# A change to a kernel

A Trainium2 kernel in Tile. Each change is traced through the code before it is run; then its result is given, and at the end why.

## The inputs

From the reference program:

~~~python
D_MODEL = 1024
BATCH = 1
SEQ = 256
DEPTH = 1
EPS = 1e-6
A_GROUPS = 8
A_GROUP_DIM = D_MODEL // A_GROUPS
A_WIDTH = A_GROUPS * A_GROUP_DIM
CHUNK = 128
B_HEADS = 8
B_HEAD_DIM = D_MODEL // 16
B_V_DIM = 2 * B_HEAD_DIM
QK_WIDTH = B_HEADS * 2 * B_HEAD_DIM
B_WIDTH = B_HEADS * B_V_DIM
Q_BLOCK = 128
IN_COLS = 2 * A_WIDTH + 2 * QK_WIDTH + B_WIDTH
N_GROUPS = 4
EXPERTS_PER_GROUP = 8
N_EXPERTS = N_GROUPS * EXPERTS_PER_GROUP
TOP_K = 2
D_EXPERT = D_MODEL // 4
MOE_BLOCK = 128
DEPTH_2 = 2
GRID_W = 64
CTX_LEN = 256
HEAD_DIM = 64
ATTN_W = D_MODEL // 2
N_Q_HEADS = ATTN_W // HEAD_DIM
N_KV_HEADS = N_Q_HEADS // 4
Q_PER_KV = N_Q_HEADS // N_KV_HEADS
KV_W = N_KV_HEADS * HEAD_DIM
POOL_W = D_MODEL // 4
POOL_WINDOWS = (2, 4, 8, 16)
N_POOL_GROUPS = len(POOL_WINDOWS)
POOL_GROUP_W = POOL_W // N_POOL_GROUPS
FFT_W = D_MODEL // 4
N_FFT_GROUPS = 4
FFT_GROUP_W = FFT_W // N_FFT_GROUPS
MIX_W = ATTN_W + POOL_W + FFT_W
IN_W = ATTN_W + 2 * KV_W + POOL_W + FFT_W
def setup_inputs(seed=0):
    out = dict(first_inputs(seed))
    for name, value in second_inputs(seed + 1).items():
        if name != "x":
            out[name + "_2"] = value
    return out
def setup_inputs(seed=0):
    import zlib
    import numpy as np
    out = dict(_drawn_inputs(seed))
    spreads = {}
    factors = {'v_norm_g': 14.325,
     'b_s': 8.96,
     'q_norm_g': 4.628,
     'k_norm_g': 3.259,
     'lambda_k1': 8.0,
     'lambda_q2': 8.0,
     'sub_norm_g': 12.29,
     'b_gate': 3.435,
     'b_rg': 31.397,
     'b_re': 17.588,
     'ctx_2': 4.879,
     'ada_b_2': 18.107,
     'q_gain_2': 40.918,
     'k_gain_2': 37.606,
     'pool_scale_2': 28.456,
     'norm2_g': 3.868,
     'c_ctx_2': 3.094,
     'ffn1_w_gu_2': 3.885,
     'ffn1_w_down_2': 3.96,
     'fft_w_2': 3.798,
     'ffn2_w_gu_2': 3.929,
     'ffn2_w_down_2': 3.912}
    for name, (base, spread) in spreads.items():
        noise = np.random.default_rng([zlib.crc32(name.encode()), seed]).standard_normal(out[name].shape)
        drawn = base * np.exp(spread * noise) if base else spread * noise
        out[name] = __import__('jax').numpy.asarray(drawn.astype(out[name].dtype))
    for name, factor in factors.items():
        out[name] = (out[name] * factor).astype(out[name].dtype)
    return out
~~~

## The kernel

This version passes the check below. Parts that the changes do not touch are left out, as marked.

~~~python
from itertools import chain
import concourse.bass as bass
import concourse.tile as tile
from concourse import mybir
F32 = mybir.dt.float32
F32R = mybir.dt.float32r
I32 = mybir.dt.int32
U32 = mybir.dt.uint32
AF = mybir.ActivationFunctionType
OP = mybir.AluOpType
AX = mybir.AxisListType
PSUM = bass.MemoryType.PSUM
DRAM = bass.MemoryType.DRAM
EPS = 1e-6
CAP = 32
EPG = 256 // CAP
NEG = -1e30
R1 = .2
RM = 0
RA = .65
TCARGS = {"schedule_with_timeline_sim": True}
KD = 3
ORD = 1
NF = 1
NA = 3
R2 = .34
R3 = 0
EB = 3
AB = 2
CUT = (0,3,5,8,11)
LAG = 1
HALF = 1
TG = ("tr",)*4
AH = 1
ME = 3
MA = 4
MP = 2
MC = 2
W1 = (4,4,4)
class Builder:
    def __init__(self, tc, A):
        self.tc, self.nc, self.A = tc, tc.nc, A
        self.side, self.mods = [], {}
        self.rate, self.credit, self.done = 0, 0, 0
        self.gate, self.tanh, self.part, self.turn_ = None, False, {}, 0
        self.K, self.rawn, self.goal = None, 0, 72
    def t(self, pool, shape, dt, tag, bufs=1):
        return pool.tile(list(shape), dt, tag=tag, bufs=bufs, name=tag)
    def dbg(self, name, ap):
        if "dbg_" + name in self.A:
            self.nc.gpsimd.dma_start(self.A["dbg_" + name], ap)
    def mm(self, shape, tag="mm"):
        n = 1
        for d in shape[1:]:
            n *= d
        p = self.ps.tile([128, 512], F32, tag=tag, bufs=self.PB[tag], name=tag)
        v = p[: shape[0], :n]
        if len(shape) == 3:
            v = v.rearrange("p (a b) -> p a b", a=shape[1])
        elif len(shape) == 4:
            v = v.rearrange("p (a b c) -> p a b c", a=shape[1], b=shape[2])
        return v
    def W(self, name, idx, cols=1024):
        self.credit += self.rate
        if self.credit >= 1:
            self.pump(int(self.credit))
            self.credit -= int(self.credit)
        hi = self.t(self.wp, [128, 1024], F32R, "whi", self.HB[0])
        lo = self.t(self.wp, [128, 1024], F32R, "wlo", self.HB[1])
        raw = self.raw()
        src = raw[:, :cols]
        self.nc.sync.dma_start(src, self.A[name][idx])
        self.nc.scalar.activation(out=hi[:, :cols], in_=src, func=AF.Copy)
        self.nc.vector.tensor_tensor(out=lo[:, :cols], in0=src, in1=hi[:, :cols].bitcast(F32), op=OP.subtract)
        return hi, lo
    def raw(self):
        self.rawn += 1
        if self.K is not None and self.rawn % 2:
            return self.t(self.K, [128, 1024], F32, "rawk", 4)
        return self.t(self.wp, [128, 1024], F32, "raw", self.RAW)
    def pump(self, n):
        while self.side and n > 0:
            try:
                next(self.side[0])
                n -= 1
                self.done += 1
            except StopIteration:
                self.side.pop(0)
    def need(self, L, third):
        n = max(72 * L + 24 * third, self.done)
        self.pump(n + -n % 4 - self.done)
    def split(self, src, hi, lo):
        self.nc.scalar.activation(out=hi, in_=src, func=AF.Copy)
        self.nc.vector.tensor_tensor(out=lo, in0=src, in1=hi.bitcast(F32), op=OP.subtract)
    def mm3(self, p, L, R, first, last):
        (lh, ll), (rh, rl) = L, R
        mm = self.nc.tensor.matmul
        mm(p, lh, rh, start=first, stop=False)
        mm(p, lh, rl, start=False, stop=False)
        mm(p, ll, rh, start=False, stop=last)
    def tr(self, out, in_):
        k = in_.shape[0]
        self.nc.tensor.transpose(out, in_, self.ident[:k, :k])
    def rsqrt_mean(self, ss, n, count, more=None, scaled=True):
        nc = self.nc
        v = self.t(self.sm, [128, n], F32, f"rsv{n}", 2 if n < 16 else 1)
        y = self.t(self.sm, [128, n], F32, f"rsy{n}", 4 if n == 1 else 2)
        h = self.t(self.sm, [128, n], F32, f"rsh{n}", 2 if n < 16 else 1)
        if more is None:
            nc.vector.tensor_scalar(out=v, in0=ss, scalar1=1.0 / count, scalar2=EPS, op0=OP.mult, op1=OP.add)
        else:
            nc.vector.tensor_scalar(out=v, in0=ss, scalar1=more, scalar2=1.0 / count, op0=OP.add, op1=OP.mult)
        nc.vector.tensor_scalar(out=y.bitcast(I32), in0=v.bitcast(I32), scalar1=-0.5, scalar2=float(0x5F3759DF), op0=OP.mult, op1=OP.add)
        for k, c in enumerate((3.0, 12.0, 768.0)):
            if n == 1:
                nc.vector.tensor_scalar(out=h, in0=y, scalar1=y, scalar2=v, op0=OP.mult, op1=OP.mult)
            else:
                nc.vector.tensor_tensor(out=h, in0=y, in1=y, op=OP.mult)
                nc.vector.tensor_tensor(out=h, in0=h, in1=v, op=OP.mult)
            if k == 2 and scaled:
                nc.vector.tensor_scalar(out=y, in0=y, scalar1=-(2.0 ** -13), scalar2=None, op0=OP.mult)
            nc.vector.scalar_tensor_tensor(out=y, in0=h, scalar=-c, in1=y, op0=OP.add, op1=OP.mult)
        return y
    def row_norm(self, x, i, g=None, use=None):
        nc = self.nc
        D = x.shape[2]
        ss = self.t(self.sm, [128, 1], F32, "ss", 4)
        j = self.t(self.xsp, [128, D], F32, *self.xst)
        part = self.part.pop((id(x), i), None)
        k = slice(0 if part is None else 512, D)
        nc.scalar.activation(out=j[:, k], in_=x[:, i, k], func=AF.Square, accum_out=ss)
        r = self.rsqrt_mean(ss, 1, D, part, g is not None)
        if g is None:
            nc.vector.tensor_scalar(out=j, in0=x[:, i, :], scalar1=r, scalar2=-(2.0 ** -13), op0=OP.mult, op1=OP.mult)
        else:
            for k in (slice(0, D),) if use is None else (slice(0, D // 2), slice(D // 2, D)):
                nc.vector.scalar_tensor_tensor(out=j[:, k], in0=x[:, i, k], scalar=r, in1=g[:, k], op0=OP.mult, op1=OP.mult)
                if use is not None:
                    use(j, k)
        return j
    def half(self, x, i):
        nc = self.nc
        if not HALF:
            return
        ss = self.part[id(x), i] = self.t(self.sm, [128, 1], F32, "ssp", 4)
        j = self.t(self.xsp, [128, 512], F32, "hft", 1)
        nc.scalar.activation(out=j, in_=x[:, i, 0:512], func=AF.Square, accum_out=ss)
        nc.vector.tensor_scalar(out=ss, in0=ss, scalar1=1024 * EPS, scalar2=None, op0=OP.add)
    def norm_hT(self, *a):
        for _ in self.norm_steps(*a):
            pass
    def norm_steps(self, x, gcol, scol, hh, hl, tags=None, ahead=AH):
        tags = tags or TG
        nc = self.nc
        xs = [self.row_norm(x, i) for i in range(2)]
        yield
        ps = {}
        def turn(kps):
            for kp in kps:
                ps[kp] = self.mm([128, 2, 256], tags[kp])
            for i in range(2):
                for kp in kps:
                    for kk in range(2):
                        kt = 2 * kp + kk
                        self.tr(ps[kp][:, kk, i * 128 : i * 128 + 128], xs[i][:, kt * 128 : kt * 128 + 128])
        for kp in range(4):
            if kp % ahead == 0:
                turn(range(kp, kp + ahead))
            p = ps[kp]
            s = (slice(None), slice(2 * kp, 2 * kp + 2))
            if scol is None:
                for kk in range(2):
                    kt = 2 * kp + kk
                    g = gcol[:, kt : kt + 1]
                    h, l = hh[:, kt], hl[:, kt]
                    nc.scalar.activation(out=h, in_=p[:, kk, :], func=AF.Copy, scale=g)
                    nc.vector.scalar_tensor_tensor(out=l, in0=p[:, kk, :], scalar=g, in1=h.bitcast(F32), op0=OP.mult, op1=OP.subtract)
                continue
# ... lines 179 to 187 left out
    def load(self, pool, name, shape, tag, dt=F32, idx=None, bufs=1):
        t = self.t(pool, shape, dt, tag, bufs)
        src = self.A[name] if idx is None else self.A[name][idx]
        self.nc.gpsimd.dma_start(t, src)
        return t
    def load_bc(self, pool, name, n, tag, idx=None, bufs=1):
        t = self.t(pool, [128, n], F32, tag, bufs)
        src = self.A[name] if idx is None else self.A[name][idx]
        self.nc.gpsimd.dma_start(t, src.partition_broadcast(128))
        return t
    def build(self, parts=None):
        tc, nc, A = self.tc, self.nc, self.A
        self.PB = {"mm": 3, "at": 2, "tr": 2, "ada": 1}
        with tc.tile_pool(name="glob", bufs=1) as G, \
             tc.tile_pool(name="psum", bufs=1, space=PSUM) as ps, \
             tc.tile_pool(name="dram", bufs=1, space=DRAM) as dr:
# ... lines 204 to 210 left out
            self.x = x
            self.side = [self.ada(0), self.ada(1)]
            with tc.tile_pool(name="keep", bufs=1, reuse_waits="tile") as K:
                self.K = K
# ... lines 215 to 218 left out
                keep = self.dr.tile([256, 1024], F32, tag="keep", bufs=1, name="keep")
# ... lines 220 to 222 left out
            with tc.tile_pool(name="ctxp", bufs=1, reuse_waits="tile") as C:
# ... lines 224 to 226 left out
    def proj_tok(self, name, blk0, hh, hl, ncol, tts, evac):
        kper = 1024 // ncol
        ps = [self.mm([128, ncol]) for _ in tts]
        for b in range(8 // kper):
            wh, wl = self.W(name, blk0 + b)
            for tt, p in zip(tts, ps):
                ts = slice(tt * 128, tt * 128 + 128)
                for k in range(kper):
                    kt = b * kper + k
                    c = slice(k * ncol, k * ncol + ncol)
                    self.mm3(p, (hh[:, kt, ts], hl[:, kt, ts]), (wh[:, c], wl[:, c]), kt == 0, kt == 7)
        for tt, p in zip(tts, ps):
            evac(tt, p)
    def proj_T(self, p, wb, c, act, kts=range(8)):
        for kt in kts:
            wh, wl = wb[kt // 4]
            s = slice((kt % 4) * 256 + c * 128, (kt % 4) * 256 + c * 128 + 128)
            self.mm3(p, (wh[:, s], wl[:, s]), act(kt), kt == 0, kt == 7)
    def block1(self):
        tc, nc, A = self.tc, self.nc, self.A
        x = self.x
        with tc.tile_pool(name="b1", bufs=1, reuse_waits="tile") as P:
# ... lines 249 to 263 left out
            class Normed:
                def __init__(n, blk0, n_grp, name, tl):
                    n.blk0, n.n_grp, n.tl = blk0, n_grp, tl
                    n.ss = self.t(P, [128, 2, 2, n_grp], F32, "ss_" + name)
                def proj(n, c):
                    def ev(tt, p):
                        nc.scalar.activation(out=n.tl[tt][:, c * 512 : c * 512 + 512], in_=p, func=AF.Copy)
                        j = self.t(P, [128, 512], F32, "hft", 1)
                        nc.scalar.activation(out=j, in_=p, func=AF.Square)
                        nc.vector.tensor_reduce(out=n.ss[:, tt, c], in_=j.rearrange("p (g d) -> p g d", g=n.n_grp), axis=AX.X, op=OP.add)
                    self.proj_tok("w_in", n.blk0 + 4 * c, hh, hl, 512, (0, 1), ev)
                def norm(n):
                    g = n.n_grp
                    r = self.rsqrt_mean(n.ss.rearrange("p a b c -> p (a b c)"), 4 * g, 512 // g)
                    r = r.rearrange("p (a b) -> p a b", a=2)
                    for tt in range(2):
                        v = n.tl[tt].rearrange("p (g d) -> p g d", g=2 * g)
                        nc.vector.tensor_tensor(out=v, in0=v, in1=r[:, tt][:, :, None].to_broadcast([128, 2 * g, 512 // g]), op=OP.mult)
            def wide():
                t = self.t(self.K, [128, 2, 1024], F32, "A8", 4)
                return [t[:, tt] for tt in range(2)]
# ... lines 285 to 292 left out
            def gated(g, pu):
                z = self.mm([128, 2, 128], "tr")
                for tt in range(2):
                    nc.tensor.matmul(z[:, tt], va[tt][:, g * 128 : g * 128 + 128], ws[:, g], start=True, stop=True)
                tz = self.t(P, [128, 2, 128], F32, "tz", 2)
                nc.vector.scalar_tensor_tensor(out=tz, in0=z, scalar=vg[:, g : g + 1], in1=bs[:, g][:, None, :].to_broadcast([128, 2, 128]), op0=OP.mult, op1=OP.add)
                ty = tz.rearrange("p a b -> p (a b)")
                nc.vector.tensor_tensor(out=ty, in0=ty, in1=pu, op=OP.mult)
                self.split(ty, yaT[:, 0, g], yaT[:, 1, g])
# ... lines 302 to 326 left out
            def headT(tl, gcol, tag):
                o = self.t(self.K, [128, 8, 256], F32, "A8", 4)
                for tt in range(2):
                    for h4 in range(2):
                        p = self.mm([128, 4, 128], "tr")
                        for h in range(4):
                            c = (h4 * 4 + h) * 128
                            self.tr(p[:, h], tl[tt][:, c : c + 128])
                        nc.vector.tensor_scalar(out=o[:, h4 * 4 : h4 * 4 + 4, tt * 128 : tt * 128 + 128], in0=p, scalar1=gcol, scalar2=None, op0=OP.mult)
                return o
# ... lines 337 to 345 left out
                def ev(tt, p, c=c):
                    nc.scalar.activation(out=vb[:, tt, c * 512 : c * 512 + 512], in_=p, func=AF.Copy)
# ... lines 348 to 409 left out
            def gate(br, d2, put):
                wg = [self.W("w_gate", br * 8 + 2 * d2 + b) for b in range(2)]
                for c in range(2):
                    d = 2 * d2 + c
                    pg = self.mm([128, 256])
                    self.proj_T(pg, wg, c, hact)
                    nc.scalar.activation(out=put(d), in_=pg, func=AF.Tanh, scale=0.5, bias=bg[:, br * 8 + d : br * 8 + d + 1])
                    yield
            def up(br, d2, yT, gts, done):
                wu = [self.W("w_up", br * 8 + 2 * d2 + b) for b in range(2)]
                for c in range(2):
                    d = 2 * d2 + c
                    pu = self.mm([128, 256])
                    self.proj_T(pu, wu, c, lambda kt: (yT[:, 0, kt], yT[:, 1, kt]))
                    done(d, gts[d], pu)
                    yield
            def merge():
                gts = {}
                def put(d):
                    gts[d] = self.t(P, [128, 256], F32, "gt", 2)
                    return gts[d]
                def done(d, gt, pu):
                    nc.vector.scalar_tensor_tensor(out=mA[:, d], in0=gt, scalar=1.0, in1=pu, op0=OP.add, op1=OP.mult)
                for d2 in range(4):
# ... lines 434 to 440 left out
            def add(d, gt, pu):
                t = self.t(P, [128, 256], F32, "gt", 2)
                nc.vector.scalar_tensor_tensor(out=t, in0=gt, scalar=1.0, in1=pu, op0=OP.add, op1=OP.mult)
                nc.vector.tensor_tensor(out=t, in0=t, in1=mA[:, d], op=OP.add)
                hi, lo = mT[:, 0, d], mT[:, 1, d]
                nc.scalar.activation(out=hi, in_=t, func=AF.Copy, scale=0.5)
                nc.vector.scalar_tensor_tensor(out=lo, in0=t, scalar=0.5, in1=hi.bitcast(F32), op0=OP.mult, op1=OP.subtract)
# ... lines 448 to 464 left out
                def ev(tt, p, c=c):
                    xs = x[:, tt, c * 512 : c * 512 + 512]
                    nc.vector.tensor_tensor(out=xs, in0=p, in1=xs, op=OP.add)
                self.proj_tok("w_out", 4 * c, mT[:, 0], mT[:, 1], 512, (0, 1), ev)
        self.dbg("x1", x)
    def moe(self):
        tc, nc, A = self.tc, self.nc, self.A
        x = self.x
        with tc.tile_pool(name="moe", bufs=1, reuse_waits="tile") as P:
# ... lines 474 to 511 left out
            def s(shape, tag, dt=F32):
                return self.t(P, shape, dt, tag)
# ... lines 514 to 553 left out
            E = s([128, 2, 2, 32], "E")
            M = s([128, 2, 32], "M")
# ... lines 556 to 563 left out
            pc = self.mm([1, 32], "tr")
            nc.tensor.matmul(pc, ones[:, 0:1], M[:, 0], start=True, stop=False)
            nc.tensor.matmul(pc, ones[:, 0:1], M[:, 1], start=False, stop=True)
            mx = s([1, 1], "mx")
            nc.vector.tensor_reduce(out=mx, in_=pc, axis=AX.X, op=OP.max)
            mxi = s([1, 1], "mxi", I32)
            nc.vector.tensor_copy(mxi, mx)
# ... lines 571 to 586 left out
            nc.vector.tensor_tensor(out=sq.rearrange("p a b c -> p (a b) c"), in0=slot.rearrange("p a b -> p (a b)")[:, :, None].to_broadcast([128, 4, nq]), in1=qof[:, None, :].to_broadcast([128, 4, nq]), op=OP.subtract)
            done = [0]
            def steps(n):
                while (n is None or done[0] < n) and next(ctx_steps, self) is None:
                    done[0] += 1
            def raws(name, idx):
                out = []
                for n in idx:
                    self.turn_ += 1
                    r = self.t(self.wp, [128, 1024], F32, "araw", 5) if self.turn_ % 3 == 0 else self.raw()
                    nc.sync.dma_start(r, A[name][n])
                    out.append(r)
                return out
            def onehot(q):
# ... lines 601 to 609 left out
                for n in range(2):
                    c = slice(n * 128, n * 128 + 128)
                    p = self.mm([128, 2, 128], "tr")
                    for i in range(2):
                        self.tr(p[:, i], oh[:, i, c].bitcast(F32))
                    ohT = self.t(P, [128, 2, 128], F32R, "ohT", 4)
                    nc.scalar.activation(out=ohT, in_=p, func=AF.Copy)
                    p = self.mm([128, 1], "tr")
                    for i in range(2):
                        nc.tensor.matmul(p, wo[:, i, c], ones[:, 0:1], start=(i == 0), stop=(i == 1))
                    ws = self.t(P, [128, 1], F32, "ws", 4)
                    nc.vector.tensor_copy(ws, p)
# ... lines 622 to 624 left out
            def gather(oh, k4):
                xg = self.t(P, [128, 4, 256], F32, "xg", 5)
                for k2 in range(2):
                    p = self.mm([128, 2, 256], "tr")
                    for kk in range(2):
                        kt = 4 * k4 + 2 * k2 + kk
                        for n, (src, i) in enumerate(((h2h, 0), (h2h, 1), (h2l, 0), (h2l, 1))):
                            nc.tensor.matmul(p[:, kk], src[:, i, kt * 128 : kt * 128 + 128], oh[:, i], start=(n == 0), stop=(n == 3))
                    dst = xg[:, 2 * k2 : 2 * k2 + 2]
                    if k2:
                        nc.vector.tensor_copy(dst, p)
                    else:
                        nc.scalar.activation(out=dst, in_=p, func=AF.Copy)
                return xg
            def rows4(p, lt, wf, k, first, last):
                for j in range(4):
                    r = slice(j * CAP, j * CAP + CAP)
                    nc.tensor.matmul(p[r], lt(j), wf[j][:, k * 512 : k * 512 + 512], start=first, stop=last)
            def first(g, xg, pH, b):
                wf = raws("w13", [(4 * g + j) * 4 + b for j in range(4)])
                for k in range(2):
                    def lt(j):
                        c = (4 * g + j) % EPG * CAP
                        return xg[b // 2][:, b % 2 * 2 + k, c : c + CAP]
                    rows4(pH, lt, wf, k, b == 0 and k == 0, b == 3 and k == 1)
            def turn(pH):
                hs = self.t(P, [128, 256], F32, "hs", 2)
                nc.scalar.activation(out=hs, in_=pH[:, 0:256], func=AF.Silu)
                nc.vector.tensor_tensor(out=hs, in0=hs, in1=pH[:, 256:512], op=OP.mult)
                pt = self.mm([128, 2, 128], "tr")
                for k in range(2):
                    self.tr(pt[:, k], hs[:, k * 128 : k * 128 + 128])
                hd = self.t(P, [128, 2, 128], F32, "hd", 2)
                nc.scalar.activation(out=hd, in_=pt, func=AF.Copy)
                return hd
            def second(g, hd, c):
                wf = raws("w2", [(4 * g + j) * 2 + c for j in range(4)])
                pO = self.mm([128, 512])
                for k in range(2):
                    rows4(pO, lambda j: hd[:, k, j * CAP : j * CAP + CAP], wf, k, k == 0, k == 1)
                ohT, ws = back[g]
                oh_, ol = (self.t(P, [128, 512], F32R, n, 2) for n in ("os", "ol"))
                nc.scalar.activation(out=oh_, in_=pO, func=AF.Copy, scale=ws)
                nc.vector.scalar_tensor_tensor(out=ol, in0=pO, scalar=ws, in1=oh_.bitcast(F32), op0=OP.mult, op1=OP.subtract)
                for tt in range(2):
                    p = self.mm([128, 512], "tr")
                    nc.tensor.matmul(p, ohT[:, tt], oh_, start=True, stop=False)
                    nc.tensor.matmul(p, ohT[:, tt], ol, start=False, stop=True)
                    xs_ = x[:, tt, c * 512 : c * 512 + 512]
                    nc.vector.tensor_tensor(out=xs_, in0=p, in1=xs_, op=OP.add)
# ... lines 675 to 681 left out
            for g in range(9):
# ... lines 683 to 685 left out
                for b in range(4):
                    if g < 8:
                        first(g, xg, pH, b)
                        n += 1
                        steps(8 + 27 * n // 32)
                    if g and b == 0:
                        hd = turn(last)
                    if g and 0 < b < 3:
                        second(g - 1, hd, b - 1)
                if g % 2 and g < 7:
                    oh = onehot(g // 2 + 1)
                    xg = [gather(oh, k4) for k4 in range(2)]
            steps(None)
            cnt = nc.values_load(mxi, min_val=0, max_val=256)
            with tc.If(cnt > CAP):
# ... lines 701 to 711 left out
                with tc.For_i(0, 32) as e:
                    pgu = [self.mm([128, 256], tag) for tag in ("mm", "mm", "at", "at")]
                    for b in range(4):
                        wf = self.t(P, [128, 1024], F32, "xg", 5)
                        nc.sync.dma_start(wf, A["w13"].rearrange("(e b) p c -> e b p c", b=4)[e, b])
                        for k in range(2):
                            kt = 2 * b + k
                            for f in range(4):
                                nc.tensor.matmul(pgu[f], wf[:, k * 512 + f * 128 : k * 512 + f * 128 + 128], h2T[kt // 4][:, kt % 4], start=(kt == 0), stop=(kt == 7))
                    hf = self.t(P, [128, 2, 256], F32, "gadd")
                    for f in range(2):
                        nc.scalar.activation(out=hf[:, f], in_=pgu[f], func=AF.Silu)
                        nc.vector.tensor_tensor(out=hf[:, f], in0=hf[:, f], in1=pgu[2 + f], op=OP.mult)
                    ce = self.t(P, [128, 2, 2], F32, "ce")
                    ce1 = self.t(P, [128, 2], F32, "ce1")
                    nc.vector.tensor_scalar(out=ce, in0=eid, scalar1=ctr, scalar2=None, op0=OP.is_equal)
                    nc.vector.tensor_tensor(out=ce, in0=ce, in1=wov, op=OP.mult)
                    nc.vector.tensor_reduce(out=ce1, in_=ce, axis=AX.X, op=OP.add)
                    for c in range(2):
                        wf = self.t(P, [128, 1024], F32, "xg", 5)
                        nc.sync.dma_start(wf, A["w2"].rearrange("(e b) p c -> e b p c", b=2)[e, c])
                        for i in range(2):
                            pO = self.mm([128, 512])
                            for k in range(2):
                                nc.tensor.matmul(pO, hf[:, k, i * 128 : i * 128 + 128], wf[:, k * 512 : k * 512 + 512], start=(k == 0), stop=(k == 1))
                            xs_ = x[:, i, c * 512 : c * 512 + 512]
                            nc.vector.scalar_tensor_tensor(out=xs_, in0=pO, scalar=ce1[:, i : i + 1], in1=xs_, op0=OP.mult, op1=OP.add)
                    nc.vector.tensor_scalar(out=ctr, in0=ctr, scalar1=1.0, scalar2=None, op0=OP.add)
        self.dbg("x2", x)
    def ada_begin(self):
        nc, G = self.nc, self.G
        self.cc = self.t(G, [128, 8, 32], F32, "cc")
        nc.vector.memset(self.cc, 0.0)
        c = self.load(G, "c_cols", [128, 8, 2], "ccol")
        nc.scalar.activation(out=self.cc[:, :, 0:2], in_=c, func=AF.Silu)
        self.sel = self.load(G, "c_sel", [128, 2], "csel")
    def ada(self, L):
        nc, A, G = self.nc, self.A, self.G
        d2 = self.dr.tile([2, 3, 1024], F32, tag="ada2", bufs=2, name="ada2")
        cols = self.t(G, [128, 2, 72], F32, "acols", 2)
        if L:
            cb = [self.t(G, [128, 1024], F32, "araw", 5) for _ in range(2)]
            for a in range(2):
                nc.vector.tensor_copy(cb[a][:, 0:1], self.gate[:, 0:1])
                nc.gpsimd.dma_start(cb[a], A["c_rows"][a].partition_broadcast(128))
                nc.scalar.activation(out=cb[a], in_=cb[a], func=AF.Silu)
        self.mods[L] = cols, d2
        b = self.t(G, [128, 72], F32, "abias")
        nc.gpsimd.dma_start(b, A["ada_b"][L])
        pend = []
        for n in range(72):
            if L and n % 18 == 0:
                nc.vector.tensor_copy(cols[:, :, n : n + 18], self.gate[:, 0:36].rearrange("p (a b) -> p a b", a=2))
            raw = self.t(G, [128, 1024], F32, "araw", 5)
            if L == 0 and n >= 24 and n % 24 < 5:
                nc.vector.tensor_copy(raw[:, 0:1], (self.x[:, 0] if self.gate is None else self.gate)[:, 0:1])
            nc.sync.dma_start(raw, A["ada_w0"][n] if L == 0 else A["ada_w"][n])
            if L == 0:
                pend.append(raw)
                if n % 4 == 3:
                    self.ada_rows(cols, b, n // 4, pend)
                    pend = []
            else:
                jk = self.t(G, [128, 1024], F32, "araw", 5)
                nc.vector.scalar_tensor_tensor(out=jk, in0=raw, scalar=1.0, in1=cb[1], op0=OP.mult, op1=OP.mult, accum_out=cols[:, 1, n : n + 1])
                nc.vector.scalar_tensor_tensor(out=raw, in0=raw, scalar=1.0, in1=cb[0], op0=OP.mult, op1=OP.mult, accum_out=cols[:, 0, n : n + 1])
            if n % 24 == 23:
                t = n // 24
                k = slice(24 * t, 24 * t + 24)
                if L:
                    nc.vector.tensor_tensor(out=cols[:, :, k], in0=cols[:, :, k], in1=b[:, None, k].to_broadcast([128, 2, 24]), op=OP.add)
                k = slice(24 * t + 8, 24 * t + 16)
                nc.vector.tensor_scalar(out=cols[:, :, k], in0=cols[:, :, k], scalar1=1.0, scalar2=None, op0=OP.add)
                k = slice(24 * t + 16, 24 * t + 24)
                if t != 1:
                    nc.vector.tensor_scalar(out=cols[:, :, k], in0=cols[:, :, k], scalar1=0.5, scalar2=None, op0=OP.mult)
                p = self.mm([8, 2, 128], "ada")
                for a in range(2):
                    self.tr(p[:, a], cols[:, a, k])
                r = self.t(G, [8, 2, 128], F32, "araw", 5)
                nc.scalar.activation(out=r, in_=p, func=AF.Copy)
                for a in range(2):
                    nc.gpsimd.dma_start(d2[a, t].rearrange("(r c) -> r c", c=128), r[:, a])
            yield
        self.dbg(f"mods{L}", cols)
    def ada_rows(self, cols, b, g, wf):
        nc = self.nc
        p = self.mm([128, 512], "ada")
        for kt in range(8):
            r = slice(kt % 4 * 32, kt % 4 * 32 + 32)
            nc.tensor.matmul(p[r], self.cc[:, kt], wf[kt // 2][:, kt % 2 * 512 : kt % 2 * 512 + 512], start=kt < 4, stop=kt >= 4)
        e = self.t(self.G, [128, 512], F32, "araw", 5)
        nc.scalar.activation(out=e, in_=p, func=AF.Copy)
        q = self.mm([128, 4, 2], "ada")
        for c in range(4):
            nc.tensor.matmul(q[:, c], e[:, c * 128 : c * 128 + 128], self.sel, start=True, stop=True)
        k = slice(4 * g, 4 * g + 4)
        nc.vector.tensor_tensor(out=cols[:, :, k], in0=q.rearrange("p c a -> p a c"), in1=b[:, None, k].to_broadcast([128, 2, 4]), op=OP.add)
    def seg(self, cols, a, s):
        return cols[:, a, s * 8 : s * 8 + 8]
    def grow(self, d2, a, s):
        t = self.t(self.gp, [128, 1024], F32, "grow", self.gpb)
        self.nc.gpsimd.dma_start(t, d2[a, s // 3].partition_broadcast(128))
        return t
    def gated_add(self, p, g, x, tt, c):
        nc = self.nc
        cs = slice(c * 512, c * 512 + 512)
        t = self.t(self.gp, [128, 512], F32, "gadd", 1)
        nc.vector.tensor_tensor(out=t, in0=p, in1=g[:, cs], op=OP.mult)
        nc.vector.tensor_tensor(out=x[:, tt, cs], in0=x[:, tt, cs], in1=t, op=OP.add)
    def both(self, kt):
        return self.T[:, :, 0, kt], self.T[:, :, 1, kt]
    def one(self, h):
        return lambda kt: (self.T[:, h, 0, kt], self.T[:, h, 1, kt])
    def ffn(self, P, L, f, parts, cuts, pre="", ends=(), nb=None, ada=0):
        nc = self.nc
        gu, dn = f"gu{f}", f"dn{f}"
        nb = 5 if pre else nb or 2 * max(b - a for a, b in zip(cuts, cuts[1:])) + 2
        for streams, c0, c1 in zip(parts, cuts, cuts[1:]):
            n = 256 * len(streams)
            act = streams[0][2] if len(streams) == 1 else self.both
            hid = []
            for j in range(c0, c1):
                if pre:
                    pp = [self.mm([128, 2, 256]) for c in range(2)]
                    pgu = [[pp[c][:, w] for c in range(2)] for w in range(2)]
                else:
                    pgu = [[self.mm([128, n], tag) for c in range(2)] for tag in ("mm", "at")]
                for w in range(2):
                    for b in range(2):
                        wt = self.W(gu, (L, 22 * w + 2 * j + b))
                        for c in range(2):
                            p = pgu[w][c] if n == 256 else pgu[w][c].rearrange("p (a b) -> p a b", a=2)
                            self.proj_T(p, [wt, wt], c, act, range(4 * b, 4 * b + 4))
                for c in range(2):
                    s = self.t(P, [128, n], F32, pre + "silu", 2)
                    fh = self.t(P, [128, n], F32R, pre + "fh", nb)
                    fl = self.t(P, [128, n], F32R, pre + "fl", nb)
                    if self.tanh:
                        nc.scalar.activation(out=s, in_=pgu[0][c], func=AF.Tanh, scale=0.5)
                        nc.vector.scalar_tensor_tensor(out=s, in0=s, scalar=1.0, in1=pgu[0][c], op0=OP.add, op1=OP.mult)
                        nc.vector.tensor_tensor(out=s, in0=s, in1=pgu[1][c], op=OP.mult)
                        nc.scalar.activation(out=fh, in_=s, func=AF.Copy, scale=0.5)
                        nc.vector.scalar_tensor_tensor(out=fl, in0=s, scalar=0.5, in1=fh.bitcast(F32), op0=OP.mult, op1=OP.subtract)
                    else:
# ... lines 857 to 859 left out
                    hid.append((fh, fl))
                    if ada and len(hid) == 1:
                        self.gate = fl.bitcast(F32)
                        self.rate = ada / (6 * (c1 - c0) - 4)
                    yield
            for c in range(2):
                out = [(x, 256 * i, g, tt) for i, (x, g, _) in enumerate(streams) for tt in range(2)]
                ps = [self.mm([128, 512], tag) for tag in ("mm", "mm", "at", "at")[: len(out)]]
                for i, j in enumerate(range(c0, c1)):
                    wh, wl = self.W(dn, (L, j, c))
                    for p, (x, off, g, tt) in zip(ps, out):
                        ts = slice(off + tt * 128, off + tt * 128 + 128)
                        for k in range(2):
                            fh, fl = hid[2 * i + k]
                            s = slice(k * 512, k * 512 + 512)
                            self.mm3(p, (fh[:, ts], fl[:, ts]), (wh[:, s], wl[:, s]), i == 0 and k == 0, j == c1 - 1 and k == 1)
                for p, (x, off, g, tt) in zip(ps, out):
                    self.gated_add(p, g, x, tt, c)
                    if c1 == cuts[-1] and c == 0 and any(x is e for e in ends):
                        self.half(x, tt)
                    yield
        if ada:
            self.goal += ada
            self.pump(self.goal - self.done)
            self.rate = 0
    def mixer(self, L, mods, d2, last, side):
        nc, tc, A = self.nc, self.tc, self.A
        x, ctx = self.x, self.ctx
        T = self.T
# ... lines 889 to 891 left out
        with tc.tile_pool(name="mix", bufs=1, reuse_waits="tile") as P:
# ... lines 893 to 901 left out
            v = self.t(P, [128, 4, 128], F32, "v")
            kT = [self.t(self.G, [128, 2, 512], F32R, "araw", 5) for _ in range(2)]
            S = {}
            for nm, xx, off, a in streams:
# ... lines 906 to 911 left out
            def sumsq(p, heads, dst):
                j = self.t(P, [128, 512], F32, "e", ME)[:, : heads * 64]
                nc.scalar.activation(out=j, in_=p, func=AF.Square)
                nc.vector.tensor_reduce(out=dst, in_=j.rearrange("p (g d) -> p g d", g=heads), axis=AX.X, op=OP.add)
            def weights(blk, nb):
                return [self.W("w_in2", (L, blk + b)) for b in range(nb)]
            def proj(wb, ncol, stream, ev):
                kper = 8 // len(wb)
                nm, xx, off, a = stream
                for tt in range(2):
                    p = self.mm([128, ncol])
                    ts = slice(tt * 128, tt * 128 + 128)
                    for kt in range(8):
                        wh, wl = wb[kt // kper]
                        s = slice(kt % kper * ncol, kt % kper * ncol + ncol)
                        self.mm3(p, (T[:, a, 0, kt, ts], T[:, a, 1, kt, ts]), (wh[:, s], wl[:, s]), kt == 0, kt == 7)
                        if kt % 2:
# ... lines 929 to 931 left out
            def ev_kv(nm, vt, tt, p):
                nc.scalar.activation(out=S[nm]["k"][:, tt], in_=p[:, 0:128], func=AF.Copy)
                nc.scalar.activation(out=v[:, vt], in_=p[:, 128:256], func=AF.Copy)
                sumsq(p[:, 0:128], 2, S[nm]["ss"][:, tt, 8:10])
            def ev_q(nm, vt, tt, p):
                nc.scalar.activation(out=S[nm]["q"][:, tt], in_=p, func=AF.Copy)
                sumsq(p, 8, S[nm]["ss"][:, tt, 0:8])
            def ev_pf(nm, vt, tt, p):
                nc.scalar.activation(out=S[nm]["pf"][:, tt], in_=p, func=AF.Copy)
            def rope(out, q, tt, nh):
                c_, s_ = (cs[:, tt, i][:, None, None, :].to_broadcast([128] + nh + [32]) for i in range(2))
                q1, q2 = q[..., 0:32], q[..., 32:64]
                n = nh[0] * nh[1] * 32
                def tmp():
                    return self.t(P, [128, 256], F32, "rt", 2)[:, :n].rearrange("p (a b d) -> p a b d", a=nh[0], b=nh[1])
                for o, u, w, op in ((out[..., 0:32], c_, s_, OP.subtract), (out[..., 32:64], s_, c_, OP.add)):
                    t1, t2 = tmp(), tmp()
                    nc.vector.tensor_tensor(out=t1, in0=q1, in1=u, op=OP.mult)
                    nc.vector.tensor_tensor(out=t2, in0=q2, in1=w, op=OP.mult)
                    nc.vector.tensor_tensor(out=o, in0=t1, in1=t2, op=op)
            def keys(stream):
# ... lines 953 to 971 left out
                for tt in range(2):
                    kd = kds[tt]
                    p = self.mm([128, 2, 128], "tr")
                    ts = slice(off + tt * 128, off + tt * 128 + 128)
                    for kv in range(2):
                        self.tr(p[:, kv], kd[:, kv].rearrange("p o d -> p (o d)"))
                        self.split(p[:, kv], kT[kv][:, 0, ts], kT[kv][:, 1, ts])
                    yield
            def queries(stream):
                nm, xx, off, a = stream
                d = S[nm]
                for tt in range(2):
# ... lines 984 to 991 left out
                    else:
                        qr = q8
                    qc = self.t(self.G, [128, 8, 2, 64], F32R, "araw", 5)
                    self.split(qr, qc[:, :, 0], qc[:, :, 1])
                    yield
                    d["qT"][tt] = self.t(P, [128, 8, 128], F32R, "qT", 2)
                    for h4 in range(2):
                        p = self.mm([128, 4, 128], "tr")
                        for h in range(4):
                            self.tr(p[:, h], qc[:, h4 * 4 + h].rearrange("p o d -> p (o d)").bitcast(F32))
                        nc.scalar.activation(out=d["qT"][tt][:, h4 * 4 : h4 * 4 + 4], in_=p, func=AF.Copy)
                    yield
            def attention(stream):
# ... lines 1005 to 1056 left out
            def fourier(stream):
# ... lines 1058 to 1060 left out
                for j in range(2):
# ... lines 1062 to 1071 left out
                    nc.tensor.matmul(s, fb[:, 1], ac[:, 128:256], start=True, stop=True)
                    nc.scalar.activation(out=ft[:, j, 0:129], in_=c, func=AF.Copy)
                    c = ft[:, j, 1:128]
                    nc.vector.tensor_tensor(out=ft[:, j, 255:128:-1], in0=c, in1=s[:, 1:128], op=OP.subtract)
                    nc.vector.tensor_tensor(out=c, in0=c, in1=s[:, 1:128], op=OP.add)
                    yield
                for jd in range(2):
                    p = self.mm([128, 256])
                    for j in range(2):
                        nc.tensor.matmul(p, fw[:, j, jd * 128 : jd * 128 + 128], ft[:, j], start=(j == 0), stop=(j == 1))
                    self.split(p, T[:, a, 0, 6 + jd], T[:, a, 1, 6 + jd])
                    yield
            def run(main, *rest, n=1):
                rest = chain(*rest)
                for _ in main:
                    for _ in range(n):
                        next(rest, None)
                for _ in rest:
                    pass
            def out(stream):
                nm, xx, off, a = stream
                g = self.grow(d2, a, 5)
                for c in range(2):
                    ps = [self.mm([128, 512]) for _ in range(2)]
                    for b in range(4):
                        wh, wl = self.W("w_out2", (L, 4 * c + b))
                        for tt, p in enumerate(ps):
                            ts = slice(tt * 128, tt * 128 + 128)
                            for k in range(2):
                                kt = 2 * b + k
                                s = slice(k * 512, k * 512 + 512)
                                self.mm3(p, (T[:, a, 0, kt, ts], T[:, a, 1, kt, ts]), (wh[:, s], wl[:, s]), kt == 0, kt == 7)
                    for tt, p in enumerate(ps):
# ... lines 1105 to 1134 left out
            run(out(sx))
            if not last:
                next(side)
                o = out(sc)
# ... lines 1139 to 1141 left out
    def block2(self):
        tc, nc, A = self.tc, self.nc, self.A
        x, ctx = self.x, self.ctx
        with tc.tile_pool(name="b2", bufs=1, reuse_waits="tile") as B:
# ... lines 1146 to 1148 left out
            T = self.T = self.t(B, [128, 2, 2, 8, 256], F32R, "hT")
            def steps(L, a, s):
                mods = self.mods[L][0]
                return self.norm_steps((x, ctx)[a], self.seg(mods, a, s + 1), self.seg(mods, a, s), T[:, a, 0], T[:, a, 1])
            def norm(L, a, s):
                run(steps(L, a, s))
            def stream(L, a, s):
                return (x, ctx)[a], self.grow(self.mods[L][1], a, s + 2), self.one(a)
            def run(steps):
                for _ in steps:
                    pass
            def ffn(L, f, parts, cuts, ends=()):
                with tc.tile_pool(name="ffn", bufs=1, reuse_waits="tile") as P:
                    run(self.ffn(P, L, f, parts, cuts, ends=ends))
            def alone(L, f, st, a, b, ends=()):
                return self.ffn(late, L, f, [(st,)], (a, b), "l", ends)
# ... lines 1165 to 1177 left out
            def pair(L, f, s):
# ... lines 1179 to 1182 left out
                with tc.tile_pool(name="ffn", bufs=1, reuse_waits="tile") as P:
# ... lines 1184 to 1188 left out
                    for a, b in ((2, 6), (6, 9), (9, 11)):
                        run(self.ffn(P, L, f, [(sx, sc)], (a, b), ends=(x,) if b == 11 else (), nb=10, ada=18 if b < 11 else 0))
                return sc
            with tc.tile_pool(name="late", bufs=1, reuse_waits="tile") as late:
# ... lines 1193 to 1206 left out
                def side():
                    yield from al
                    yield next(nc_)
# ... lines 1210 to 1217 left out
def _np(a):
    import numpy as np
    return np.asarray(a)
def mov(W, ncol):
    import numpy as np
    K, N = W.shape
    kper = 1024 // ncol
    w = W.reshape(K // 128 // kper, kper, 128, N // ncol, ncol)
    return np.ascontiguousarray(w.transpose(3, 0, 2, 1, 4).reshape(-1, 128, 1024))
def sta(W):
    return mov(W, 256)
def col(v, n=None):
    import numpy as np
    return np.ascontiguousarray(v.reshape(-1, 128).T)
def prep(I):
    import numpy as np
    I = {k: np.asarray(v) for k, v in I.items()}
    f = np.float32
    D = {}
    D["x"] = I["x"].reshape(2, 128, 1024)
    D["norm1_g"] = col(I["norm1_g"][0])
    w = I["w_in"][0]
    D["w_in"] = np.concatenate([mov(w[:, a : a + 1024], 512) for a in (1024, 3072, 2048, 4096)])
    D["w_u"] = sta(w[:, :1024])
    D["v_norm_g"] = np.ascontiguousarray(I["v_norm_g"][0].T)
    D["b_gate"] = col(I["b_gate"][0])
    D["qk_g"] = np.stack([np.concatenate([I[n][0]] * 2) for n in ("q_norm_g", "k_norm_g")], axis=1)
    D["sub_g"] = I["sub_norm_g"][0].reshape(128, 1)
    D["b_s"] = I["b_s"][0].reshape(1024)
    D["w_s"] = np.ascontiguousarray(I["w_s"][0].transpose(2, 0, 1))
    D["lam4"] = np.concatenate([I[n][0] for n in ("lambda_q1", "lambda_q2", "lambda_k1", "lambda_k2")])
    D["w_gate"] = sta(I["w_gate"][0])
    D["w_up"] = np.concatenate([sta(I["w_up_a"][0]), sta(I["w_up_b"][0])])
    D["w_out"] = mov(I["w_out"][0], 512)
    D["norm2_g"] = I["norm2_g"][0]
    wr = np.concatenate([I["w_rg"][0], I["w_re"][0]], axis=1)
    D["w_r"] = np.ascontiguousarray(wr.reshape(8, 128, 36).transpose(1, 0, 2))
    D["b_r"] = np.concatenate([I["b_rg"][0], I["b_re"][0]])
    w13 = np.concatenate([I["w1"][0], I["w3"][0]], axis=2)
    D["w13"] = np.ascontiguousarray(w13.reshape(32, 4, 2, 128, 512).transpose(0, 1, 3, 2, 4).reshape(128, 128, 1024))
    D["w2"] = np.ascontiguousarray(I["w2"][0].reshape(32, 2, 128, 2, 512).transpose(0, 3, 2, 1, 4).reshape(64, 128, 1024))
    D["c_ident"] = np.eye(128, dtype=f)
    r = np.arange(128)
    D["c_tri"] = (r[:, None] <= r[None, :]).astype(f)
    d = np.full((128, 384), NEG, f)
    for tt, c0 in ((0, 0), (1, 128)):
        dd = (tt * 128 + r[:, None]) - np.arange((tt + 1) * 128)[None, :]
        d[:, c0 : c0 + (tt + 1) * 128] = np.where(dd >= 0, -dd, NEG)
    D["c_dist"] = d
    D["c_iota"] = np.arange(256, dtype=f)
    D["c_qoff"] = 256 * np.arange(32 // EPG, dtype=f)
    D["c_rows"] = np.concatenate([I["c_2"], I["c_ctx_2"][None]])
    D["ada_w0"] = mov(I["ada_w_2"][0], 512)
    D["ada_w"] = np.ascontiguousarray(I["ada_w_2"][1].T).reshape(72, 128, 1024)
    D["c_cols"] = np.ascontiguousarray(D["c_rows"].reshape(2, 8, 128).transpose(2, 1, 0))
    sel = np.zeros((4, 32, 2), f)
    sel[:, 0, 0] = sel[:, 1, 1] = 1
    D["c_sel"] = sel.reshape(128, 2)
    D["ada_b"] = np.stack([col(v) for v in I["ada_b_2"]])
    D["ctx"] = np.ascontiguousarray(I["ctx_2"].reshape(2, 128, 1024).transpose(1, 0, 2))
    for n in (1, 2):
        D[f"gu{n}"] = np.stack([sta(w) for w in I[f"ffn{n}_w_gu_2"]])
        D[f"dn{n}"] = np.stack([mov(w, 512).reshape(2, 11, 128, 1024).transpose(1, 0, 2, 3) for w in I[f"ffn{n}_w_down_2"]])
    D["w_in2"] = np.stack([np.concatenate([mov(w[:, 512:768], 256), mov(w[:, :512], 512), mov(w[:, 768:], 512)]) for w in I["w_in_2"]])
    D["q_gain"], D["k_gain"] = I["q_gain_2"], I["k_gain_2"]
    pw = np.zeros((2, 128, 2, 128), f)
    for g in range(4):
        a = (g % 2) * 64
        pw[:, a : a + 64, g // 2, a : a + 64] = I["pool_w_2"][:, g]
    D["pool_w"] = pw
    D["pool_s"] = I["pool_scale_2"].reshape(2, 2, 128).transpose(0, 2, 1)
    D["fft_w"] = I["fft_w_2"].reshape(2, 2, 128, 256).transpose(0, 2, 1, 3)
    perm = np.concatenate([np.r_[p * 64 : p * 64 + 64, (p + 4) * 64 : (p + 4) * 64 + 64] for p in range(4)] + [np.arange(512, 1024)])
    D["w_out2"] = np.stack([mov(w[perm], 512) for w in I["w_out_2"]])
    D["final_gain"] = I["final_gain_2"]
    tok = np.arange(256)
    row, cl = (tok // 64).astype(f), (tok % 64).astype(f)
    inv = (f(10000.0) ** (-np.arange(16, dtype=f) / f(16))).astype(f)
    ang = np.concatenate([row[:, None] * inv, cl[:, None] * inv], axis=1).astype(f)
    D["c_rope"] = np.stack([np.cos(ang), np.sin(ang)], axis=1).reshape(2, 128, 2, 32).transpose(1, 0, 2, 3)
    th = 2 * np.pi * (np.outer(tok, tok) % 256) / 256
    D["c_fft"] = np.concatenate([np.cos(th)[:, :129], np.sin(th)[:, 1:128]], axis=1).astype(f).reshape(2, 128, 256).transpose(1, 0, 2)
    t64 = np.arange(64)
    th = 2 * np.pi * (np.outer(t64, t64) % 64) / 64
    blk = np.zeros((128, 2, 128))
    for a in (0, 64):
        blk[a : a + 64, 0, a : a + 64] = np.cos(th) / 128
        blk[a : a + 64, 1, a : a + 64] = -np.sin(th) / 128
    D["c_blk"] = blk.astype(f)
    P = np.zeros((256, 4, 256))
    for g, w in enumerate((2, 4, 8, 16)):
        lo, hi = np.clip(tok - w // 2, 0, 256), np.clip(tok + w - w // 2, 0, 256)
        for t in range(256):
            P[lo[t] : hi[t], g, t] = 1.0 / (hi[t] - lo[t])
            P[t, g, t] -= 1.0
    D["c_pool"] = P.astype(f).reshape(2, 128, 4, 256).transpose(2, 1, 0, 3)
    return {k: np.ascontiguousarray(v, dtype=f) for k, v in D.items()}
def kernel(**inputs):
    import concourse.bacc as bacc
    import numpy as np
    from concourse.bass_utils import run_bass_kernel_spmd
    D = prep(inputs)
    nc = bacc.Bacc("TRN2", target_bir_lowering=False, num_devices=1)
    A = {k: nc.dram_tensor(k, v.shape, mybir.dt.from_np(v.dtype), kind="ExternalInput").ap() for k, v in D.items()}
    A["out"] = nc.dram_tensor("out", (256, 1024), F32, kind="ExternalOutput").ap()
    with tile.TileContext(nc, **TCARGS) as tc:
        Builder(tc, A).build()
    r = run_bass_kernel_spmd(nc, [D], core_ids=[0])
    return r.results[0]["out"].reshape(1, 256, 1024)
~~~

## The check

Each version is built for the chip and then run in the instruction-level simulator with its race detector on. The run must end, and the outputs must be finite and agree with the reference within bounds. A version can fail by a data race, a semaphore race, a deadlock, NaN or inf, wrong values, a read of memory that it has not written, or a refusal by the build. The simulator fills memory that was never written with NaN and refuses most reads of bytes that still belong to an earlier tile. Tile gives a tile its slot at its first write; tiles of one tag take their slots in the order in which the code first writes them, while other ready work may be reordered; a deadlock over slots is found when the kernel is built.

## Change 1, to the kernel above

~~~diff
--- before.py
+++ after.py
@@ -87,7 +87,7 @@
             except StopIteration:
                 self.side.pop(0)
     def need(self, L, third):
-        n = max(72 * L + 24 * third, self.done)
+        n = max(72 * L + 24 * third + (8 if L == 0 and third == 2 else 0), self.done)
         self.pump(n + -n % 4 - self.done)
     def split(self, src, hi, lo):
         self.nc.scalar.activation(out=hi, in_=src, func=AF.Copy)
@@ -758,7 +758,7 @@
         self.mods[L] = cols, d2
         b = self.t(G, [128, 72], F32, "abias")
         nc.gpsimd.dma_start(b, A["ada_b"][L])
-        pend = []
+        pend, p4 = [], None
         for n in range(72):
             if L and n % 18 == 0:
                 nc.vector.tensor_copy(cols[:, :, n : n + 18], self.gate[:, 0:36].rearrange("p (a b) -> p a b", a=2))
@@ -769,14 +769,17 @@
             if L == 0:
                 pend.append(raw)
                 if n % 4 == 3:
-                    self.ada_rows(cols, b, n // 4, pend)
+                    if n < 24:
+                        self.ada_rows(cols, b, n // 4, pend)
+                    else:
+                        p4 = self.ada_tiles(p4 if n % 16 != 11 else None, cols, b, n, pend)
                     pend = []
             else:
                 jk = self.t(G, [128, 1024], F32, "araw", 5)
                 nc.vector.scalar_tensor_tensor(out=jk, in0=raw, scalar=1.0, in1=cb[1], op0=OP.mult, op1=OP.mult, accum_out=cols[:, 1, n : n + 1])
                 nc.vector.scalar_tensor_tensor(out=raw, in0=raw, scalar=1.0, in1=cb[0], op0=OP.mult, op1=OP.mult, accum_out=cols[:, 0, n : n + 1])
-            if n % 24 == 23:
-                t = n // 24
+            if n % 24 == 23 and (L or n != 47) or n == 55 and not L:
+                t = n // 24 if n != 55 else 1
                 k = slice(24 * t, 24 * t + 24)
                 if L:
                     nc.vector.tensor_tensor(out=cols[:, :, k], in0=cols[:, :, k], in1=b[:, None, k].to_broadcast([128, 2, 24]), op=OP.add)
@@ -807,6 +810,24 @@
             nc.tensor.matmul(q[:, c], e[:, c * 128 : c * 128 + 128], self.sel, start=True, stop=True)
         k = slice(4 * g, 4 * g + 4)
         nc.vector.tensor_tensor(out=cols[:, :, k], in0=q.rearrange("p c a -> p a c"), in1=b[:, None, k].to_broadcast([128, 2, 4]), op=OP.add)
+    def ada_tiles(self, p, cols, b, n, wf):
+        nc = self.nc
+        s = (n - 24) // 4 % 4
+        if s == 0:
+            p = self.mm([128, 512], "ada")
+        for k in range(2):
+            for j in range(4):
+                nc.tensor.matmul(p[j * 32 : j * 32 + 32], self.cc[:, 2 * s + k], wf[j][:, k * 512 : k * 512 + 512], start=s == 0 and k == 0, stop=s == 3 and k == 1)
+        if s == 3:
+            e = self.t(self.G, [128, 512], F32, "araw", 5)
+            nc.scalar.activation(out=e, in_=p, func=AF.Copy)
+            q = self.mm([128, 4, 128], "ada")
+            for c in range(4):
+                self.tr(q[:, c], e[:, c * 128 : c * 128 + 128])
+            k = slice(n - 15, n + 1)
+            for a in range(2):
+                nc.vector.tensor_tensor(out=cols[:, a, k].rearrange("p (j c) -> p j c", j=4), in0=q.rearrange("p c (j m) -> p j c m", m=32)[..., a], in1=b[:, k].rearrange("p (j c) -> p j c", j=4), op=OP.add)
+        return p
     def seg(self, cols, a, s):
         return cols[:, a, s * 8 : s * 8 + 8]
     def grow(self, d2, a, s):
@@ -1267,7 +1288,8 @@
     D["c_iota"] = np.arange(256, dtype=f)
     D["c_qoff"] = 256 * np.arange(32 // EPG, dtype=f)
     D["c_rows"] = np.concatenate([I["c_2"], I["c_ctx_2"][None]])
-    D["ada_w0"] = mov(I["ada_w_2"][0], 512)
+    w = mov(I["ada_w_2"][0], 512)
+    D["ada_w0"] = np.concatenate([w[:24], w[24:].reshape(3, 4, 4, 128, 1024).transpose(0, 2, 1, 3, 4).reshape(48, 128, 1024)])
     D["ada_w"] = np.ascontiguousarray(I["ada_w_2"][1].T).reshape(72, 128, 1024)
     D["c_cols"] = np.ascontiguousarray(D["c_rows"].reshape(2, 8, 128).transpose(2, 1, 0))
     sel = np.zeros((4, 32, 2), f)
~~~

### Trace

1. Hunks in order.
 - `need`: the target for `L == 0`, `third == 2` goes from 48 to 56.
 - `ada`: `p4` is added to carry a PSUM view of tag "ada" across generator steps.
 - `ada`, L == 0: groups with n < 24 keep `ada_rows`; later groups call `ada_tiles`, which touches tags "ada" (1 bank) and "araw" (5 slots).
 - `ada`, tail: the segment tail that ran at n = 47 moves to n = 55 for L == 0, with t = 1.
 - `ada_tiles`: new. It has 32-row matmuls into `p`, a copy `e`, four transposes into `q`, and two adds into `cols`.
 - `prep`: `ada_w0` blocks 24..71 are permuted.

2. Weight order. `mov(ada_w, 512)` has kper 2 and 18 column tiles, so block index = 4·tile + kb, with kb covering kt 2kb and 2kb+1. `w[24:]` has 48 blocks, which are tiles 6..17. `reshape(3, 4, 4, ...)` gives (super, tile j, kb), and the transpose gives (super, kb, j). So blocks 24..27 are kb 0 of tiles 6..9, 28..31 are kb 1, and 36..39 are kb 3. The result is 24 + 48 = 72 blocks, the shape `A["ada_w0"][n]` indexes. The name `w` is rebound only after its earlier uses; the later `w` names are bound by their own loops.

3. Do the matmuls pick the right K slice? `s = (n - 24) // 4 % 4`: n = 27 gives 0, 31 gives 1, 35 gives 2, 39 gives 3, 43 gives 0, 55 gives 3, 59 gives 0, 71 gives 3. `wf[j][:, k * 512 : k * 512 + 512]` is kt = 2s + k of tile j, and the stationary operand is `self.cc[:, 2 * s + k]`, [128, 32]. They match. K is 128 and M is 32, so the outputs sit at partitions 0, 32, 64 and 96: four column tiles, each 512 fp32 wide, one bank.

4. Do four accumulation groups in one bank spoil each other? At n = 27, k = 0, each j issues `start=s == 0 and k == 0` once for its own quadrant; k = 1 and the next three calls have start False. The Trainium skill's PSUM page gives the zero region on trn2 as the bank times the 32-partition quadrants written, so j = 1's start leaves quadrant 0's bits. The eighth matmul of each quadrant, s = 3 and k = 1, stops it. All row groups are full, so these are not different row tiles.

5. Is any partition of `p` unwritten when `e` copies all 128? `cc` is [128, 8, 32], with `nc.vector.memset(self.cc, 0.0)` before columns 0:2 receive silu(c). All 32 rows of each quadrant are therefore written: rows 0 and 1 real, rows 2..31 zero. `e` and then `q` are finite.

6. Carrying `p` with a single "ada" slot. `p4 if n % 16 != 11 else None`: 27, 43 and 59 are all 11 mod 16, exactly the s = 0 calls, where `p` is made afresh. At 31, 35 and 39 the carried view passes through and `return p` renews it. Who else takes "ada" in between? `ada_rows` stops at n = 23. The tail's `self.mm([8, 2, 128], "ada")` at n = 47 would fall between s = 1 and s = 2 of super 1; the condition `(L or n != 47)` excludes it there. At 55 and 71 the tail follows the s = 3 call in the same iteration. The tail at 23 precedes 27.

7. Inside s = 3: `e` reads `p`, then `q` takes the same single bank. `q`'s first write waits for the release of `p`, whose last accessor is the ACT copy to `e`; the transposes need `e` anyway, so there is no cycle. Next, `p` at n = 43 waits for the two adds that read `q`, and these depend only on `q`, `b` and earlier accesses to `cols`. At 55 the tail's `p` waits likewise.

8. "araw" slots. Each group of four raws is consumed by matmuls in the call at n % 4 == 3, whether s is 0 or 3; only the PSUM partials outlive it. At s = 3, `e` is the fifth araw beside four raws, the same peak as `ada_rows`. The next raw takes the oldest slot, whose readers, the matmuls, wait for DMAs and the "ada" bank. No slot is held pending a later group.

9. Output layout. `q[p, c, m]` is e[m, 128c + p], and m = 32j + a is conditioning row a of tile j. `q.rearrange("p c (j m) -> p j c m", m=32)[..., a]` is [128, 4, 4] with steps 32 and 128. The destination `cols[:, a, k]`, viewed as (j c), has column n - 15 + 4j + c. For n = 39 that is 24..39: tile 6 + j, chunk c belongs at 4(6 + j) + c = 24 + 4j + c. For n = 55 it is 40..55; for 71, 56..71. `b[:, k]` has the same view. Each add has one PSUM input, one SBUF input and an SBUF output on VectorE; all are fp32 and partitions start at 0. The transposes are fp32 with the ident already used at k = 128.

10. Tail at n = 55, L == 0: t = 1, k = 32..39 gets +1. Those columns were completed at n = 39 and receive the add once. k = 40..47 was completed at this very n = 55, before the transpose. The 0.5 factor is skipped by `t != 1`. `d2[a, 1]` is written here. At n = 71, t = 2: columns 48..55 date from 55 and 56..71 from 71; +1 goes to 56..63 and 0.5 to 64..71. For L = 1, n = 47 still enters and n = 55 does not.

11. Could a consumer of the second third read `cols` or `d2[:, 1]` before n = 55 is traced? With `need(0, 2)`, n is max(56, done), and `pump` runs until 56 yields have returned; the yield after iteration 55 is number 56, so both writes precede the reader. With done = 50 the pump gives 6 more; with done = 57 it rounds to 60. The callers are among the omitted lines of `block2`/`pair`, so whether every reader goes through `need` is not visible and is not guessed at.

12. Steps 48..55 can now be traced earlier. Iterations 48..52 copy from `self.gate`, or from x if the gate is None. The printed setter is under `if ada and len(hid) == 1`, with `self.goal` starting at 72: printed ada work there counts from a finished ada(0). So x is the source the printed lines suggest. It is a live tile, and Tile orders its later writes behind this read. The copied column is then overwritten by the raw's DMA.

13. Weighing. Layout, flags, bank turnover and slots all close. The riskiest new access is the "ada" bank held over sixteen steps, closed by `(L or n != 47)` with the tail moved to 55; next is the later completion of `cols[40:48]`, closed by the +8 in `need`. What remains is unseen callers. The forecast is a pass.

Verdict before the run: it passes the check (chance of passing: 88 in 100).

### Result

The version passed the check. It also gave the right result on a Trainium2 chip.

## Why change 1 passed

A near version deadlocked:

~~~text
DeadlockException: Deadlock detected!
Tile abias_11744 (needed by I-11745, InstDMACopy from kernel.py::760) is waiting for a slot of tag 'abias' (without tag= or offset=, a tile's tag is its name) of pool 'glob' (bufs=1); all of that tag's slots are held by abias_257.
Tile ada_8143 (needed by I-8144, InstMatmult from kernel.py::103) is waiting for a slot of tag 'ada' (without tag= or offset=, a tile's tag is its name) of pool 'psum' (bufs=1); all of that tag's slots are held by ada_7901.
[cut]
~~~

From that version to this one:

~~~diff
--- before.py
+++ after.py
@@ -88,5 +88,5 @@
                 self.side.pop(0)
     def need(self, L, third):
-        n = max(72 * L + 24 * third, self.done)
+        n = max(72 * L + 24 * third + (8 if L == 0 and third == 2 else 0), self.done)
         self.pump(n + -n % 4 - self.done)
     def split(self, src, hi, lo):
@@ -779,6 +779,6 @@
                 nc.vector.scalar_tensor_tensor(out=jk, in0=raw, scalar=1.0, in1=cb[1], op0=OP.mult, op1=OP.mult, accum_out=cols[:, 1, n : n + 1])
                 nc.vector.scalar_tensor_tensor(out=raw, in0=raw, scalar=1.0, in1=cb[0], op0=OP.mult, op1=OP.mult, accum_out=cols[:, 0, n : n + 1])
-            if n % 24 == 23:
-                t = n // 24
+            if n % 24 == 23 and (L or n != 47) or n == 55 and not L:
+                t = n // 24 if n != 55 else 1
                 k = slice(24 * t, 24 * t + 24)
                 if L:
~~~

The easiest break is the single "ada" slot (`"ada": 1`, `bufs=self.PB[tag]`). In the second super-group `p4` is first written at n = 43 and last at n = 55, and its slot comes free only after `e` has read it.

The near version's `if n % 24 == 23:` ran the tail at n = 47, between the second and third calls. Its `p = self.mm([8, 2, 128], "ada")` asked for the slot that `p4` held. The message agrees: ada_8143, needed by an InstMatmult, waits on ada_7901. That these are the tail's transpose target and the carried `p4` is likely; the message does not name them so.

The cycle, by the code and the stated order of first writes within a tag: the tail's `r` is an "araw" tile filled from the tail's `p`, so the raws of n = 48 onward queue behind `r`, and `p4` needs those raws to finish. The abias wait is likely a consequence: `ada(0)` never finishes with its `b`.

`(L or n != 47) or n == 55 and not L` puts the tail after the adds that read `q`, so nothing carried is open. It also lets `cols[40:48]` be written first; at n = 47 they were not. The +8 in `need` raises the least that `need(0, 2)` asks for to 56 steps, through n = 55; the new tail without it was not run.

The trace in hindsight. The forecast was right. Step 6 decided it: the n = 47 tail would fall between s = 1 and s = 2, and the new condition excludes it. It did not follow the "araw" order that makes the wait a cycle.

Step 13 is false in "held over sixteen steps": `p` is written at n = 43, 47, 51 and 55, so the bank is held over 13 iterations, 43 to 55.

Step 11 left the callers in omitted lines open, and step 12 rested on a guess about `self.gate`. The passing check shows that neither led to a failure there, and the chip run gave the right result.

To carry over. When an accumulator in a one-slot tag is carried across generator steps, check every other request for that tag between its first write and its last read, including whether the blocked code queues a tile of another tag ahead of the inputs the accumulator still needs. If the publishing step moves later, check that the demand count moves with it.
